# A change to a kernel

A Trainium2 kernel in Tile. Each change is traced through the code before it is run; then its result is given, and at the end why.

## The inputs

From the reference program:

~~~python
D_MODEL = 1024
BATCH = 1
SEQ = 1024
DEPTH = 1
PLE_DIM = 256
ATTN_HEADS = 8
ATTN_KV_HEADS = 2
ATTN_HEAD_DIM = 64
ATTN_GROUPS = ATTN_HEADS // ATTN_KV_HEADS
WINDOW = 128
ATTN_BLOCK = 128
ROPE_THETA = 10000.0
DN_HEADS = 4
DN_HEAD_DIM = 128
DN_CONV = 4
DN_CHUNK = 64
D_FF = 4 * D_MODEL
EPS = 1e-6
ATTN_Q = ATTN_HEADS * ATTN_HEAD_DIM
ATTN_KV = ATTN_KV_HEADS * ATTN_HEAD_DIM
DN_W = DN_HEADS * DN_HEAD_DIM
MIX_WIDTH = ATTN_Q + DN_W
SPLIT_SIZES = (ATTN_Q, ATTN_KV, ATTN_KV, DN_W, DN_W, DN_W, DN_W, DN_HEADS, DN_HEADS)
D_IN = sum(SPLIT_SIZES)
CONV_CH = 3 * DN_W
CHUNK = 64
N_META = 16
Q_BLOCK = 128
CONV_W = 256
CONV_K = 3
MLA_HEADS = 8
QK_NOPE = 64
QK_ROPE = 32
QK_HEAD = QK_NOPE + QK_ROPE
V_HEAD = 64
MLA_W = MLA_HEADS * V_HEAD
Q_RANK = 256
KV_RANK = 128
RET_HEADS = 4
RET_HEAD = 64
RET_W = RET_HEADS * RET_HEAD
D_MIX = CONV_W + MLA_W + RET_W
IN_SPLITS = (CONV_W, CONV_W, CONV_W, CONV_W, Q_RANK, KV_RANK, QK_ROPE, MLA_W, RET_W, RET_W, RET_W, RET_W)
def setup_inputs(seed=0):
    out = dict(first_inputs(seed))
    for name, value in second_inputs(seed + 1).items():
        if name != "x":
            out[name + "_2"] = value
    return out
def setup_inputs(seed=0):
    import zlib
    import numpy as np
    out = dict(_drawn_inputs(seed))
    spreads = {}
    factors = {'norm_mix': 3.377,
     'dn_norm': 5.652,
     'sinks': 8.0,
     'norm_mlp': 2.946,
     'norm_ple': 173.474,
     'conv_b_2': 33.397,
     'q_a_norm_2': 8.0,
     'kv_a_norm_2': 8.0,
     'q_norm_2': 8.0,
     'k_norm_2': 8.0,
     'ret_norm_2': 14.861}
    for name, (base, spread) in spreads.items():
        noise = np.random.default_rng([zlib.crc32(name.encode()), seed]).standard_normal(out[name].shape)
        drawn = base * np.exp(spread * noise) if base else spread * noise
        out[name] = __import__('jax').numpy.asarray(drawn.astype(out[name].dtype))
    for name, factor in factors.items():
        out[name] = (out[name] * factor).astype(out[name].dtype)
    return out
~~~

## The kernel

This version passes the check below. Parts that the changes do not touch are left out, as marked.

~~~python
import math
from contextlib import ExitStack
import numpy as np
import concourse.bass as bass
import concourse.tile as tile
from concourse import mybir
from concourse._compat import with_exitstack
F32 = mybir.dt.float32
F32R = mybir.dt.float32r
I32 = mybir.dt.int32
AF = mybir.ActivationFunctionType
ALU = mybir.AluOpType
AX = mybir.AxisListType
P = 128
D = 1024
NT = 1024
HT = 512
# ... lines 18 to 24 stand in the diff
HOLD1 = 4.0
HOLD2 = 2.0
WAIT0 = 8.0
NEG = -1e30
MAGIC = float(0x5F3759DF)
LOG1P = [2.0 / (2 * i + 1) for i in range(9)]
RET_G = [1.0 - 2.0 ** (-5 - h) for h in range(4)]
VEC = {}
CON = {}
def _cols(table, spec):
    at = 0
# ... lines 36 to 54 left out
def two_blocks_kernel(ctx: ExitStack, tc: tile.TileContext, a: dict, out: bass.AP):
    nc = tc.nc
    V, S, G, T = nc.vector, nc.scalar, nc.gpsimd, nc.tensor
    PS = bass.MemoryType.PSUM
# ... lines 59 to 66 left out
    def merge(*streams):
        live = [[g, w, 0.0, 0.0, None] for g, w in streams]
        while live:
            for s in live:
                if s[4] and s[4]():
                    s[4] = None
                    s[2] = max(s[2], s[1] * min([o[2] / o[1] for o in live if not o[4] and o is not s] or [0.0]))
            free = [s for s in live if not s[4] and s[3] <= clock[0]]
            if not free:
                s = min([s for s in live if not s[4]], key=lambda s: s[3])
                yield s[3] - clock[0]
                free = [s]
            s = min(free, key=lambda s: s[2] / s[1])
            at = clock[0]
            try:
                wait = next(s[0])
            except StopIteration:
                live.remove(s)
                continue
            s[2] += clock[0] - at
            s[3] = clock[0]
            if callable(wait):
                s[4] = wait
            elif isinstance(wait, tuple):
                s[1], s[2] = wait[0], s[2] * wait[0] / s[1]
            else:
                s[3] += wait or 0.0
            yield
    def weave(*streams):
        for _ in merge(*streams):
            pass
# ... lines 98 to 102 left out
    wp = ctx.enter_context(tc.tile_pool(name="wp", bufs=2))
    xp = ctx.enter_context(tc.tile_pool(name="xp", bufs=8))
    sm = ctx.enter_context(tc.tile_pool(name="sm", bufs=4))
    bks = ctx.enter_context(ExitStack())
    mx = bks.enter_context(tc.tile_pool(name="mx", bufs=2, space=PS))
    de = bks.enter_context(tc.tile_pool(name="de", bufs=2, space=PS))
    bk = bks.enter_context(tc.tile_pool(name="bk", bufs=4, space=PS))
# ... lines 110 to 126 left out
    def rsqrt(x, n, pool=None, rows=P):
# ... lines 128 to 133 left out
        for _ in range(3):
# ... lines 135 to 138 left out
    def bank(pool, tag, bufs):
        return lambda shape, name: pool.tile(shape, F32, tag=tag, name=name, bufs=bufs)
# ... lines 141 to 146 left out
        raw = wp.tile([P, n], F32, tag="raw", name="raw", padded_shape=[P, 1024], bufs=3)
        nc.sync.dma_start(raw, src)
        if dst is None:
            hi = wp.tile([P, n], F32R, tag="whi", name="whi", padded_shape=[P, 1024])
# ... lines 151 to 161 left out
    def new_x(pool=None):
        pool = pool or xp
        return ([pool.tile([P, HT], F32R, tag="xh", name="xh", bufs=8) for _ in range(KT)],
                [pool.tile([P, HT], F32R, tag="xl", name="xl", bufs=8) for _ in range(KT)])
    def load_x(src, x_pool, pool, tag, order=range(KT)):
        x = new_x(x_pool)
        for k in order:
            ld = pool.tile([P, HT], F32, tag=tag, name="ld", bufs=2)
            nc.sync.dma_start(ld, src[:, k, :])
            split(x[0][k], x[1][k], ld)
        return x
    def project_fm(src, x, emit, bank):
        hi, lo, raw = load_w(src, 1024)
        ps = bank([P, HT], "ps_fm")
# ... lines 176 to 178 left out
        emit(ps, raw)
    def project_steps(src, x, emit, bank):
        hi, lo, raw = load_w(src, 1024)
        ps = bank([P, HT], "ps_fm")
# ... lines 183 to 187 left out
        emit(ps, raw)
    def project_tm(srcs, n, x, emit, bank, order=(0, 1, 2, 3)):
        ps = [bank([P, n], "ps_tm") for _ in range(4)]
        for i in order:
            hi, lo, raw = load_w(srcs[i], 2 * n)
            for t in range(4):
                ts_ = slice(t * 128, t * 128 + 128)
                for kk in range(2):
                    k = 2 * i + kk
                    c = slice(kk * n, kk * n + n)
                    first, last = i == order[0] and kk == 0, i == order[3] and kk == 1
# ... lines 199 to 204 stand in the diff
        acc = pool.tile([P, HT], F32, tag="n_acc", name="n_acc", bufs=1)
        for k in range(KT):
            if k == 0:
                S.activation(acc, h[:, 0, :], AF.Square)
                continue
            sq = pool.tile([P, HT], F32, tag="n_sq", name="n_sq", bufs=2)
            S.activation(sq, h[:, k, :], AF.Square)
            V.tensor_tensor(acc, acc, sq, op=ALU.add)
        yield 4.0
        ss = bank([P, 4], "n_ss")
# ... lines 215 to 220 left out
        rb = bank([P, HT], "n_rb")
        for t in range(4):
            mm(rb[:, t * 128:t * 128 + 128], r[:, t:t + 1].to_broadcast([P, P]), ident, True, True)
        for k in range(KT):
# ... lines 225 to 229 left out
            split(dest[0][k], dest[1][k], u)
        yield 12.0 if plain is None else 6.0
    def split(hi, lo, x):
        S.activation(hi, x, AF.Copy)
        V.tensor_tensor(lo, x, hi.bitcast(F32), op=ALU.subtract)
    def out_mlp(half, h, yp, bank):
        yx = load_x(y_d[half], xp, yp, "rsq")
# ... lines 237 to 239 left out
        for f in range(8):
            project_fm(a["w_o"][f], yx,
                       lambda ps, raw, f=f: V.tensor_tensor(h[:, f, :], h[:, f, :], ps, op=ALU.add), bank)
            yield
        m = new_x()
        yield from norm(yp, h, vc("norm_mlp"), bank, dest=m)
        def up(g, ys):
            for i in range(4):
                yh = yp.tile([P, HT], F32R, tag="yh", name="yh", bufs=6)
                yl = yp.tile([P, HT], F32R, tag="yl", name="yl", bufs=6)
                def emit(ps, raw, yh=yh, yl=yl):
# ... lines 251 to 254 left out
                    split(yh, yl, q)
                project_fm(a["w_up"][4 * g + i], m, emit, bank)
                ys.append((yh, yl))
                yield
        def down(g, ys):
            for cb in range(4):
                hi, lo, _ = load_w(a["w_down"][g, cb], 1024)
                for f2 in range(2):
                    ps = bank([P, HT], "ps_dn")
# ... lines 264 to 269 left out
        prev = []
        yield from up(0, prev)
        for g in range(8):
            nxt = []
            if g < 7:
                yield from up(g + 1, nxt)
            yield from down(g, prev)
            prev = nxt
    def gate_final(half, h, gp, x_pool, bank):
        t0 = half * HT
        pT = [gp.tile([P, 2, HT], F32R, tag=f"pT{i}", name="pT") for i in range(2)]
        for t in range(4):
            pt_ = gp.tile([P, 256], F32, tag="p_in", name="p_in", bufs=1)
            nc.sync.dma_start(pt_, a["p"][t0 + t * 128:t0 + t * 128 + 128, :])
            pp = bank([P, 2, P], "p_pp")
            for k in range(2):
                trans(pp[:, k, :], pt_[:, k * 128:k * 128 + 128], ident)
            split(pT[0][:, :, t * 128:t * 128 + 128], pT[1][:, :, t * 128:t * 128 + 128], pp)
        yield
        gx = new_x(x_pool)
        yield from norm(gp, h, vc("norm_ple"), bank, dest=gx)
        for f in range(8):
            wph, wpl, _ = load_w(a["w_pp"][f], 256)
            pl = bank([P, HT], "ple_ps")
# ... lines 294 to 298 left out
            def emit(ps, raw):
# ... lines 300 to 303 left out
            project_fm(a["w_pg"][f], gx, emit, bank)
            yield
        yield from norm(gp, h, vc("norm_final"), bank, plain=h)
        u = new_x(x_pool)
        yield from norm(gp, h, vc("ln_w_2"), bank, dest=u)
# ... lines 309 to 311 left out
        for t in range(4 * half):
            for n in range(2):
                xo = gp.tile([P, HT], F32, tag="x_out", name="x_out", bufs=2)
                pp = bank([P, HT], "xo_pp")
# ... lines 316 to 322 left out
    with ExitStack() as c1:
        md = c1.enter_context(tc.tile_pool(name="md", bufs=1))
        c1a = ctx.enter_context(ExitStack())
        m1 = c1a.enter_context(tc.tile_pool(name="m1", bufs=1))
        c1p = m1.tile([P, NC1], F32, name="con1")
# ... lines 328 to 331 left out
        kT = m1.tile([P, 5 * P], F32, name="kT")
        halo = m1.tile([P, 12, 3], F32, name="halo")
        sink8 = m1.tile([P, 8], F32, name="sink8")
        V.tensor_scalar(sink8, vc("sinks"), 8.0, None, op0=ALU.mult)
        nea = md.tile([P, 4], F32, name="nea")
        S.activation(nea, vc("a_log"), AF.Exp)
        V.tensor_scalar(nea, nea, -1.0, None, op0=ALU.mult)
        l_d = [dr.tile([4, P, 4, P], F32, name=f"l_d{i}") for i in range(2)]
        t_d = [dr.tile([4, P, 4, P], F32, name=f"t_d{i}") for i in range(2)]
        zero = m1.tile([P, 4, P], F32, tag="a_y", name="zero")
        G.memset(zero, 0.0)
        for i in range(2):
            for c in range(4):
                G.dma_start(t_d[i][c], zero)
# ... lines 346 to 351 stand in the diff
            tmp = m1.tile([P, 10, 32], F32, tag="a_y", name="a_tmp")
            v3 = qkv[:, 0:640].rearrange("p (h d) -> p h d", d=64)
            r3 = rt.rearrange("p (h d) -> p h d", d=64)
            cs = bh(k1("cosA")[:, tg * 32:tg * 32 + 32], 10)
            sn = bh(k1("sinA")[:, tg * 32:tg * 32 + 32], 10)
            t1, t2, o1, o2 = v3[:, :, 0:32], v3[:, :, 32:64], r3[:, :, 0:32], r3[:, :, 32:64]
            G.tensor_tensor(o1, t1, cs, op=ALU.mult)
            G.tensor_tensor(tmp, t2, sn, op=ALU.mult)
            G.tensor_tensor(o1, o1, tmp, op=ALU.subtract)
            G.tensor_tensor(o2, t2, cs, op=ALU.mult)
            G.tensor_tensor(tmp, t1, sn, op=ALU.mult)
            G.tensor_tensor(o2, o2, tmp, op=ALU.add)
            return rt
        def attention_scores(half, t, qkv, rt, out_):
            tg = half * 4 + t
            vt = m1.tile([P, 2, 2, 64], F32R, tag="a_v", name="a_v", bufs=3)
            vhl[tg] = vt
            for g in range(2):
                src = qkv[:, 640 + 64 * g:704 + 64 * g]
                split(vt[:, g, g, :], vt[:, g, 1 - g, :], src)
            pq = mx.tile([P, HT], F32, tag="mx", name="a_pq")
            for j in range(4):
                trans(pq[:, j * 128:j * 128 + 128], rt[:, j * 128:j * 128 + 128], ident)
            pk = mx.tile([P, P], F32, tag="mx", name="a_pk")
            trans(pk, rt[:, 512:640], ident)
            qT = m1.tile([P, HT], F32, tag="a_qT", name="a_qT", bufs=2)
# ... lines 378 to 382 left out
            mxs = m1.tile([P, 8], F32, tag="a_mx", name="a_mx", bufs=2)
            den = m1.tile([P, 8], F32, tag="a_den", name="a_den", bufs=2)
            pr = {}
            for jp in range(2):
                sc = [mx.tile([P, 2, 256], F32, tag="mx", name="a_sc") for _ in range(2)]
                for jj in range(2):
                    j = 2 * jp + jj
                    for g in range(2):
                        rows = slice(64 * g, 64 * g + 64)
# ... lines 392 to 398 stand in the diff
                        V.tensor_tensor_reduce(
                            out=s[:, jj, lo_:], in0=sc[g][:, jj, lo_:], in1=k1("maskA")[:, lo_:], scale=1.0,
                            scalar=sink8[:, i:i + 1], op0=ALU.add, op1=ALU.max, accum_out=mxs[:, i:i + 1])
                    i0 = 4 * g + 2 * jp
                    V.tensor_scalar(mxs[:, i0:i0 + 2], mxs[:, i0:i0 + 2], -0.125, None, op0=ALU.mult)
                    for i in (i0, i0 + 1):
                        S.activation(pr[i][:, lo_:], pr[i][:, lo_:], AF.Exp, bias=mxs[:, i:i + 1],
                                     scale=0.125, accum_out=den[:, i:i + 1])
                yield
            es = m1.tile([P, 8], F32, tag="a_es", name="a_es", bufs=2)
# ... lines 409 to 414 left out
            out_.append(pr)
        def attention_values(half, t, pr):
            tg = half * 4 + t
            y32 = m1.tile([P, HT], F32, tag="a_y", name="a_y")
            tmp2 = m1.tile([P, HT], F32, tag="a_rt", name="a_y2", bufs=2)
            for g in range(2):
                parts = []
                for kb in range(2):
                    if kb == 0 and tg == 0:
                        continue
                    pp = mx.tile([P, HT], F32, tag="mx", name="a_pp")
                    for j in range(4):
                        trans(pp[:, j * 128:j * 128 + 128], pr[4 * g + j][:, kb * 128:kb * 128 + 128], ident)
                    ph = m1.tile([P, HT], F32R, tag="a_ph", name="a_ph", bufs=2)
                    pl = m1.tile([P, HT], F32R, tag="a_pl", name="a_pl", bufs=2)
                    split(ph, pl, pp)
                    parts += [(vhl[tg - 1 + kb][:, g].rearrange("p a d -> p (a d)"), ph),
                              (vhl[tg - 1 + kb][:, g].rearrange("p a d -> p (a d)"), pl)]
                po = mx.tile([P, HT], F32, tag="mx", name="a_po")
                for n, (l, r) in enumerate(parts):
                    mm(po, l, r, n == 0, n == len(parts) - 1)
                own, oth = slice(64 * g, 64 * g + 64), slice(64 - 64 * g, 128 - 64 * g)
                S.activation(tmp2[own], po[oth], AF.Copy)
                V.tensor_tensor(y32[own], po[own], tmp2[own], op=ALU.add)
                yield
            G.dma_start(y_d[half][:, 0:4, t * 128:t * 128 + 128], y32.rearrange("p (j q) -> p j q", j=4))
# ... lines 441 to 479 left out
        def conv_silu(half, f, ps, gt):
            acc = m1.tile([P, HT], F32, tag="c_a", name="c_a", bufs=3)
            th = m1.tile([P, HT], F32, tag="c_t", name="c_t", bufs=3)
# ... lines 483 to 494 left out
            if f < 8:
                S.activation(acc, th, AF.Square)
                def sums():
                    ps_ = bk.tile([P, 4], F32, tag="bk", name="c_ss")
                    for t in range(4):
                        mm(ps_[:, t:t + 1], acc[:, t * 128:t * 128 + 128], ones[:, 0:1], True, True)
                    V.tensor_copy(gt["ss"][:, f // 4, :, f % 4], ps_)
                late.append(sums)
        def delta_scales(gt):
            ss = gt["ss"].rearrange("p n c h -> p (n c h)")
# ... lines 505 to 510 left out
            V.tensor_tensor(vbf, sk, gt["beta"], op=ALU.mult)
            V.scalar_tensor_tensor(cc, vbf, -1.0, sk, op0=ALU.mult, op1=ALU.mult)
            V.tensor_scalar(vbf, vbf, 0.5, None, op0=ALU.mult)
            V.tensor_tensor(nce, cc, gt["eg"], op=ALU.mult)
            gt.update(sq=sq, cc=cc, nce=nce, vbf=vbf)
# ... lines 516 to 519 left out
        def delta_pre(half, c, gt):
            v4 = lambda x: x.rearrange("p (h d) -> p h d", h=4)
            qT, kT2 = load_qk(half, c)
            e = md.tile([P, 4, P], F32, tag="d_e", name="d_e", bufs=2)
            G.dma_start(e, gt["gct"][4 * c:4 * c + 4, :].unsqueeze(0).to_broadcast([P, 4, P]))
            for h in range(4):
                S.activation(e[:, h, :], e[:, h, :], AF.Abs, bias=gt["gc"][:, 4 * c + h:4 * c + h + 1], scale=-1.0)
            S.activation(e, e, AF.Exp, scale=-1.0)
            e1 = md.tile([P, 4, P], F32, tag="d_e1", name="d_e1")
            G.tensor_tensor(e1, e, bh(tril, 4), op=ALU.mult)
            G.tensor_tensor(e, e, bh(triu, 4), op=ALU.mult)
            pkk = de.tile([P, 4, P], F32, tag="de", name="d_pkk")
            pkq = de.tile([P, 4, P], F32, tag="de", name="d_pkq")
            for h in range(4):
                mm(pkk[:, h, :], kT2[:, h, :], kT2[:, h, :], True, True)
            for h in range(4):
                mm(pkq[:, h, :], kT2[:, h, :], qT[:, h, :], True, True)
            L = md.tile([P, 4, P], F32, tag="d_L", name="d_L", bufs=4)
            for h in range(4):
                V.scalar_tensor_tensor(L[:, h, :], pkk[:, h, :], gt["cc"][:, 4 * c + h:4 * c + h + 1], e1[:, h, :],
                                       op0=ALU.mult, op1=ALU.mult)
            G.dma_start(l_d[half][c], L)
            at = md.tile([P, HT], F32, tag="d_at", name="d_at", bufs=4)
            V.tensor_tensor(v4(at), pkq, e, op=ALU.mult)
            return dict(at=at, L=L)
        def delta_solve(half, pre):
            xt = md.tile([64, 32, 32], F32, tag="d_qk", name="f_x", bufs=2)
            tm = md.tile([64, HT], F32, tag="d_e1", name="f_t")
            def diag(m, b):
                return m[32 * b:32 * b + 32, :, 32 * b:32 * b + 32].rearrange("r h c -> h r c")
# ... lines 550 to 565 stand in the diff
                dt = md.tile([P, 4, P], F32, tag="d_dt", name="d_dt")
                V.transpose(dt.rearrange("p h c -> p (h c)"), dd.rearrange("p h c -> p (h c)"))
                Lo = pre[c]["L"]
                for b in range(4):
                    bs = slice(32 * b, 32 * b + 32)
                    G.memset(Lo[bs, :, bs], 0.0)
                def four(l, r, name):
                    p_ = de.tile([P, 4, P], F32, tag="de", name=name)
                    for h in range(4):
                        mm(p_[:, h, :], l[:, h, :], r[:, h, :], True, True)
                    return p_
                pn = four(dt, Lo, "s_pn")
                pnt = four(Lo, dt, "s_pnt")
                N = md.tile([P, 4, P], F32, tag="s_N", name="s_N")
                S.activation(N, pn, AF.Copy)
                y = md.tile([P, 4, P], F32, tag="s_y", name="s_y", bufs=2)
                V.tensor_tensor(y, pnt, bh(ident, 4), op=ALU.add)
                for _ in range(2):
# ... lines 584 to 592 stand in the diff
            qT, kT2 = load_qk(half, c)
            vT = md.tile([P, 4, P], F32, tag="d_e", name="d_v", bufs=2)
            G.dma_start(vT, qkv_d[half][:, 8:12, c * 128:c * 128 + 128])
            pk = de.tile([P, 4, P], F32, tag="de", name="d_pk")
            for h in range(4):
                trans(pk[:, h, :], kT2[:, h, :], ident)
            kd = md.tile([P, HT], F32, tag="d_kd", name="d_kd", bufs=2)
            V.tensor_tensor(v4(kd), pk, bc(gt["kdf"][:, i4], 128), op=ALU.mult)
            pv = de.tile([P, 4, P], F32, tag="de", name="d_pv")
# ... lines 602 to 604 left out
            V.tensor_tensor(v4(vb), pv, bc(gt["vbf"][:, i4], 128), op=ALU.mult)
            pr.update(qT=qT, kT2=kT2, kd=kd, vb=vb, sq=gt["sq"][:, i4], nce=gt["nce"][:, i4])
        def delta_scan(half, c, gt, pr, gz):
# ... lines 608 to 633 left out
            else:
                for h in range(4):
                    V.scalar_tensor_tensor(S1[:, hs[h]], S0[:, hs[h]], gt["egl"][:, 4 * c + h:4 * c + h + 1], pst[:, hs[h]],
# ... lines 637 to 644 left out
            else:
# ... lines 646 to 648 left out
                V.tensor_tensor(v4(o), v4(pqs), bc(gt["eg"][:, i4], 128), op=ALU.mult)
# ... lines 650 to 667 left out
        def gate_z(ps):
            th = m1.tile([P, HT], F32, tag="c_t", name="z_t", bufs=3)
            S.activation(th, ps, AF.Tanh, scale=0.5)
            gz = md.tile([P, HT], F32, tag="z_g", name="z_g", bufs=4)
            V.scalar_tensor_tensor(gz, th, 1.0, ps, op0=ALU.add, op1=ALU.mult)
            V.scalar_tensor_tensor(gz.rearrange("p (h d) -> p h d", h=4), gz.rearrange("p (h d) -> p h d", h=4), 0.5,
                                   bh(vc("dn_norm"), 4), op0=ALU.mult, op1=ALU.mult)
            return gz
        def project1(half):
            t0 = half * HT
# ... lines 678 to 685 stand in the diff
                        nc.sync.dma_start(xs[i][n], a["x"][t0 + t * 128:t0 + t * 128 + 128, n * HT:n * HT + HT])
                        sq = m1.tile([P, HT], F32, tag="c_t", name="x_sq", bufs=3)
                        S.activation(sq, xs[i][n], AF.Square, accum_out=ms[:, t, n:n + 1])
                cs = slice(tp * 256, tp * 256 + 256)
                for kq in range(4):
                    pp = bk.tile([P, 2, 2, P], F32, tag="bk", name="x_pp")
                    for kk in range(2):
                        k = 2 * kq + kk
                        for i in range(2):
                            trans(pp[:, kk, i, :], xs[i][k // 4][:, (k % 4) * 128:(k % 4) * 128 + 128], ident)
                        (S.copy if kk else V.tensor_copy)(xr[k][:, cs], pp[:, kk].rearrange("p t q -> p (t q)"))
            r4 = m1.tile([P, 4], F32, tag="x_ms", name="x_ms", bufs=2)
            V.tensor_tensor(r4, ms[:, :, 0], ms[:, :, 1], op=ALU.add)
            V.tensor_scalar(r4, r4, 1.0 / D, EPS, op0=ALU.mult, op1=ALU.add)
            r = rsqrt(r4, 4)
            rb = bk.tile([P, HT], F32, tag="bk", name="x_rb")
# ... lines 702 to 758 stand in the diff
        ha, ha_end = pool_at("ha", "right")
        h0 = ha.tile([P, KT, HT], F32, name="h0")
        for _ in out_mlp(0, h0, yp, bank(bk, "bk", 4)):
            pass
    bks.close()
    pm, _ = pool_at("pm")
    con2 = pm.tile([P, NC2], F32, name="con2")
    nc.scalar.dma_start(con2, a["con2"])
    def k2(name, rows=P):
# ... lines 768 to 789 left out
    def meta_norm(tp, b):
        xm = [tp.tile([16, HT], F32, tag="x_out", name="xm", bufs=2) for _ in range(2)]
        ss = tp.tile([P, 2], F32, name="m_ss")[:16]
# ... lines 793 to 798 left out
        r = rsqrt(ss[:, 0:1], 1, tp, rows=16)
# ... lines 800 to 805 left out
    def meta_product(p_, raw, m, cols=slice(0, 16)):
        for k in range(KT):
            mm(p_, raw[:, k * m:k * m + m], um[:, k, cols], k == 0, k == KT - 1)
    def latents(half, u, st, lt, b):
        cT = [st.tile([P, 3, HT], F32R, name=f"cT{i}") for i in range(2)]
        sqs = []
        for n in range(3):
            gn = vc("lat_g")[:, n:n + 1]
            def emit(ps, raw):
                sq = st.tile([P, HT], F32, tag="kn", name="l_sq", bufs=2)
                S.activation(sq, ps, AF.Square)
                sqs.append(sq)
# ... lines 818 to 821 left out
                if n == 2 and half == 0:
                    pc = b([P, 16], "pc")
                    meta_product(pc, raw, 128)
                    ck = st.tile([P, 2, 16], F32, name="ckm")
                    ckm = [st.tile([P, 16], F32R, name=f"ckm{i}") for i in range(2)]
                    S.activation(ck[:, 0, :], pc, AF.Square)
                    V.tensor_scalar(ck[:, 1, :], pc, gn, None, op0=ALU.mult)
                    split(ckm[0], ckm[1], ck[:, 1, :])
                    lt["ckm"], lt["sqm"] = ckm, ck[:, 0, :]
            project_fm(a["w_lat"][n], u, emit, b)
            yield
        w64 = st.tile([P, KT, 64], F32R, tag="sq", name="w64")
        raw = load_w(a["w_kr"], 256, (w64[:, :, 0:32], w64[:, :, 32:64]), "p (k c) -> p k c")[2]
# ... lines 835 to 838 left out
        kf = st.tile([64, HT + 16], F32, tag="sq", name="kf")
# ... lines 840 to 852 left out
        ms = st.tile([P, 9], F32, name="l_ms")
# ... lines 854 to 860 left out
        lt["r"] = rsqrt(ms, 9, st)
# ... lines 862 to 866 left out
        kr = st.tile([P, 5, 5, 32], F32, name="kr")
# ... lines 868 to 873 left out
        skr = st.tile([P, 5], F32, name="skr")
# ... lines 875 to 885 left out
    def kv_tile(st, rows, ck, rkv, kr, skr, vdram, kcol, b1, b2):
        kv = [b1([P, 4, P], "kv_ps")[:rows] for _ in range(2)]
# ... lines 888 to 893 left out
        vdst = st.tile([P, 8, 64], F32, tag="kv_v", name="kv_v")[:rows]
        kn = st.tile([P, 8, 96], F32, tag="kn", name="kv_kn", bufs=2)[:rows]
# ... lines 896 to 899 left out
        sq = st.tile([P, 8, 96], F32, tag="sq", name="kv_sq")[:rows, :, 0:64]
        ss = st.tile([P, 8], F32, tag="ss", name="kv_ss", bufs=2)[:rows]
# ... lines 902 to 904 left out
        r = rsqrt(ss, 8, st, rows=rows)
        V.tensor_tensor(kn[:, :, 0:64], kn[:, :, 0:64], bc(r, 64), op=ALU.mult)
        G.tensor_tensor(kn[:, :, 64:96], bh(kr, 8), bc(r, 32), op=ALU.mult)
        def turn():
            kT = st.tile([96, 8, P], F32, tag="kT", name="kv_kT")[:, :, :rows]
# ... lines 910 to 916 left out
    def q_tile(st, half, t, cT, rq, b1, b2):
        tg = half * 4 + t
        ts_ = slice(t * 128, t * 128 + 128)
        pq = [b1([P, 4, 96], "q_ps") for _ in range(2)]
# ... lines 921 to 927 left out
        qn = st.tile([P, 8, 96], F32, tag="kn", name="q_n", bufs=2)
        for n in range(2):
            S.activation(qn[:, 4 * n:4 * n + 4, :], pq[n], AF.Copy, scale=rq)
        ss = st.tile([P, 8], F32, tag="ss", name="q_ss", bufs=2)
        sq = st.tile([P, 8, 96], F32, tag="sq", name="q_sq")
# ... lines 933 to 935 left out
        r = rsqrt(ss, 8, st)
        qr = st.tile([P, 2, 8, 32], F32, tag="kv_v", name="q_r")
# ... lines 938 to 941 left out
        def turn():
            qT = st.tile([96, 8, P], F32, tag="kT", name="q_T")
# ... lines 944 to 951 left out
    def heads(half, u, side, b, b1, b2):
        st, st_end = pool_at(f"st{half}", side)
        lt = {}
        yield from latents(half, u, st, lt, b)
        yield from mla_gates(half, u, st, b)
        turn = None
        for name, n in (("w_ukv", 512), ("w_uq", 768)):
            for i in range(2):
                lt_w[i] = st.tile([P, 1536], F32R, tag=f"lw{i}", name="lw")
# ... lines 961 to 964 left out
            if name == "w_ukv" and half == 0:
                tiles.append((kv_tile, (st, 16, lt["ckm"], lt["r"][:16, 8:9], lt["kr"][:16, 4, :], lt["skr"][:16, 4:5],
                                        vm_d.rearrange("h p d -> p h d"), 0, b1, b2)))
            for t in range(4):
                tg = half * 4 + t
                if name == "w_ukv":
                    ck = [c[:, 2, t * 128:t * 128 + 128] for c in lt["cT"]]
                    tiles.append((kv_tile, (st, P, ck, lt["r"][:, 4 + t:5 + t], lt["kr"][:, t, :], lt["skr"][:, t:t + 1],
                                            v_d[:, :, tg, :].rearrange("h p d -> p h d"), 16 + tg * 128, b1, b2)))
                else:
                    tiles.append((q_tile, (st, half, t, lt["cT"], lt["r"][:, t:t + 1], b1, b2)))
            for fn, args in tiles:
                nxt = fn(*args)
# ... lines 978 to 981 left out
                turn = nxt
# ... lines 983 to 986 left out
    def mla_gates(half, u, st, b):
        for f in range(4):
            def emit(ps, raw):
                th = st.tile([P, HT], F32, tag="kn", name="mz_t", bufs=2)
# ... lines 991 to 993 left out
            yield from project_steps(a["w_f2"][8 + f], u, emit, b)
            yield
    def conv_mixer(half, u, m2, b):
        for f in range(2):
# ... lines 998 to 1026 left out
            for i, emit in ((0, emit_x), (2, emit_c), (1, emit_b), (3, emit_z)):
                yield from project_steps(a["w_f2"][2 * i + f], u, emit, b)
                yield
    def retention(half, u, rp, b, b1):
# ... lines 1031 to 1039 left out
        for n in range(8):
            def emit(ps, raw):
# ... lines 1042 to 1052 left out
            got = []
            yield from project_steps(a["w_ret"][n], u, lambda ps, raw: got.append(emit(ps, raw)), b)
            x = got[0]
# ... lines 1056 to 1061 left out
            elif n < 6:
# ... lines 1063 to 1109 left out
        for t in range(4):
            ts_ = slice(t * 128, t * 128 + 128)
            sc = rp.tile([P, 2, 2, P], F32, tag="r_sc", name="r_sc", bufs=2)
            ps = [b1([P, 2, P], "r_psc") for _ in range(2)]
# ... lines 1114 to 1121 left out
            px = [b1([P, 2, 64], "r_px") for _ in range(2)]
# ... lines 1123 to 1158 left out
    def mla_scores(am, job, bs):
        half, pr_, qh, kh = job["half"], job["pr"], job["qh"], job["kh"]
        parts = job["parts"] = {}
        for i in range(2):
# ... lines 1163 to 1171 left out
            for ci, (s, e) in enumerate(cuts):
# ... lines 1173 to 1180 left out
                prs.append(pr)
# ... lines 1182 to 1198 left out
    def mla_values(am, job, bt):
        tg, pr_, parts, po = job["half"] * 4 + 2 * job["pr"], job["pr"], job["parts"], job["po"]
        tiles = [-1, tg + 1] + list(range(tg + 1))
# ... lines 1202 to 1210 left out
        for g0 in range(0, len(tiles), 2):
# ... lines 1212 to 1214 left out
            for n, kt in enumerate(tiles[g0:g0 + 2]):
# ... lines 1216 to 1220 left out
                split(hi[:rows, n, i0 * 128:], lo[:rows, n, i0 * 128:], pp[:rows, n, i0 * 128:])
                ph[kt] = (hi[:rows, n, i0 * 128:], lo[:rows, n, i0 * 128:], i0)
            yield
            if g0 >= LAG:
                for _ in range(2):
# ... lines 1226 to 1233 left out
    def mla(half, am, bs, bt, bo):
        nv = 4 * half + 4
        nk = 16 + HT * (half + 1)
        prev = None
        def finish(job):
            yield from mla_values(am, job, bt)
# ... lines 1240 to 1249 left out
        for h in range(8):
# ... lines 1251 to 1267 left out
            split(vh[:, 0:nv, e, :], vh[:, 0:nv, 1 - e, :], vr[:, 0:nv, :])
            split(vmh[:, e, :], vmh[:, 1 - e, :], vr[0:16, nv, :])
            po = None
            for pr_ in range(2):
                job = dict(half=half, h=h, pr=pr_, qh=qh, kh=kh, vh=vh, vmh=vmh, o32=o32, tmp=tmp, mz=mz)
                streams = [(mla_scores(am, job, bs), 1.0)]
                if prev is not None:
                    streams.append((finish(prev), 1.0))
                yield from merge(*streams)
# ... lines 1277 to 1279 left out
                prev = job
        yield from finish(prev)
        yield
    def out_fm(half, pool, b):
        t0 = half * HT
        yx = load_x(y2_d[half], None, pool, "r_x")
        yield
        for f in range(8):
            xr = pool.tile([P, HT], F32, tag="r_sc", name="xr", bufs=2)
            nc.sync.dma_start(xr, x1_d[half][:, f, :])
            yield from project_steps(a["w_of"][f], yx, lambda ps, raw: V.tensor_tensor(xr, xr, ps, op=ALU.add), b)
# ... lines 1291 to 1298 left out
    def out_tm(half, pool, b):
        t0 = half * HT
        yx = load_x(y2_d[half], None, pool, "r_x", (0, 1, 6, 7, 2, 3, 4, 5))
        for g in range(2):
            gs = slice(g * 512, g * 512 + 512)
            xr = [pool.tile([P, 2, HT], F32, tag=tag, name="xr") for tag in (("r_zg", "r_v"), ("r_kd", "r_o"))[g]]
            for n in range(2):
                nc.sync.dma_start(xr[n], x1_d[half][n * 256:n * 256 + 256, gs].rearrange("(t p) c -> p t c", p=128))
            def emit(t, ps):
# ... lines 1308 to 1314 stand in the diff
    pools = {}
    def first_half():
        xs, xs_end = pool_at("xs")
        gp, gp_end = pool_at("gp0")
        meta_norm(gp, mxb)
        yield
        yield from gate_final(0, h0, gp, xs, sidb)
        gp_end()
        ha_end()
        yield from heads(0, ux[0], None, sidb, mxb, mxb)
        rp, rp_end = pool_at("rt0")
        yield from conv_mixer(0, ux[0], rp, sidb)
        yield from retention(0, ux[0], rp, sidb, mxb)
        rp_end()
        xs_end()
        flags["xs"] = True
        am, am_end = pool_at("am0")
        yield from mla(0, am, mxb, sidb, pob)
# ... lines 1333 to 1335 left out
    def second_half():
        h1 = hb.tile([P, KT, HT], F32, name="h1")
        yield from out_mlp(1, h1, yp, bulk)
        yp_end()
        gp, gp_end = pool_at("gp1", "right")
        yield from gate_final(1, h1, gp, None, bulk)
        gp_end()
        hb_end()
        pools["bp"] = pool_at("bp", "right")[0]
        yield lambda: "xs" in flags
        yield from heads(1, ux[1], "right", bulk, bulk, bulk)
        yield lambda: "mla0" in flags
        am = pool_at("am", "right")[0]
        yield from mla(1, am, mxb, sidb, pob)
    def fill():
        yield lambda: "bp" in pools
        bp = pools["bp"]
        yield from retention(1, ux[1], bp, bulk, bulk)
        yield from conv_mixer(1, ux[1], bp, bulk)
        yield lambda: "mla0" in flags
        yield (W3,)
        yield from out_fm(0, bp, bulk)
    nth = [0]
    def mxsb(shape, name):
# ... lines 1360 to 1366 stand in the diff
def _tm(w, n):
    g = w.shape[1] // n
    return np.ascontiguousarray(w.reshape(4, 2, 128, g, n).transpose(3, 0, 2, 1, 4)).reshape(g, 4, 128, 2 * n)
def _pc(v):
    return np.ascontiguousarray(v.reshape(-1, 128).T)
def _rows(v):
    return np.broadcast_to(v[None, :], (128, v.shape[0]))
def _rope(pos, dim):
    inv = (1.0 / (np.float32(10000.0) ** (np.arange(0, dim, 2, dtype=np.float32) / np.float32(dim)))).astype(np.float32)
# ... lines 1376 to 1379 left out
def _constants():
# ... lines 1381 to 1388 left out
    for h in (0, 2, 1, 3):
        m = np.float64(RET_G[h]) ** np.abs(c - p)
        retm.append(np.where(p // 64 <= c // 64, m, 0.0) * 0.125)
# ... lines 1392 to 1399 left out
    ct, st = cr.T[i % 32], sr.T[i % 32] * sgn
    rtab = np.stack([np.stack([t[:, 16 + 512 * h:528 + 512 * h] for t in (ct, st)], axis=1) for h in range(2)])
# ... lines 1402 to 1406 left out
    c2 = np.concatenate([rgq[:, [0, 2, 1, 3]], rgk, rgm, rgs, _tiles(cm[16:]), _tiles(sm[16:]), head(cm), head(sm),
                         perm, ct[:, :16], st[:, :16]], axis=1).astype(f)
    return c0, c1, c2, np.concatenate(retm, axis=1).astype(f), rtab.astype(f)
def _arrays(i):
# ... lines 1411 to 1413 left out
    at = np.concatenate([q, w[:, 512:768], w[:, 2816:2824]], axis=1)
# ... lines 1415 to 1438 left out
    arrays = {
        "x": i["x"][0], "p": i["p"][0, 0], "meta": i["meta_tokens_2"],
        "w_at": _tm(at, 388), "w_dn": _fm(w[:, 768:2304]), "w_dz": _tm(w[:, 2304:2816], 512)[0],
# ... lines 1442 to 1444 left out
        "w_f2": _fm(np.concatenate([w2[:, 0:1024], w2[:, 1440:1952]], axis=1)), "w_ret": _fm(ret), "w_out": _tm(i["w_out_2"][0], 512), "w_of": _fm(i["w_out_2"][0]),
# ... lines 1446 to 1461 left out
def kernel(**inputs):
    from concourse.bass_utils import run_bass_kernel_spmd as run
# ... lines 1464 to 1467 left out
~~~

## The check

Each version is built for the chip and then run in the instruction-level simulator with its race detector on. The run must end, and the outputs must be finite and agree with the reference within bounds. A version can fail by a data race, a semaphore race, a deadlock, NaN or inf, wrong values, a read of memory that it has not written, or a refusal by the build. The simulator fills memory that was never written with NaN and refuses most reads of bytes that still belong to an earlier tile. Tile gives a tile its slot at its first write; tiles of one tag take their slots in the order in which the code first writes them, while other ready work may be reordered; a deadlock over slots is found when the kernel is built.

## Change 1, to the kernel above

~~~diff
--- before.py
+++ after.py
@@ -18,7 +18,14 @@
 KT = 8
 EPS = 1e-6
 LAG = 4
+XB = 4
+AB = 8
 W1 = 0.4
+WA = 0.5
+WD = 0.5
+DH1 = 8.0
+DH2 = 20.0
+DH3 = 10.0
 NBK = 3
 W2 = 0.5
 W3 = 1.0
@@ -199,6 +206,7 @@
                     mm(ps[t], x[0][k][:, ts_], hi[:, c], first, False)
                     mm(ps[t], x[0][k][:, ts_], lo[:, c], False, False)
                     mm(ps[t], x[1][k][:, ts_], hi[:, c], False, last)
+            yield
         for t in range(4):
             emit(t, ps[t])
     def norm(pool, h, gain, bank, dest=None, plain=None):
@@ -346,6 +354,7 @@
         vhl = {}
         late = []
         state = {"S": None}
+        got1 = {}
         def attention_rope(half, t, qkv):
             tg = half * 4 + t
             rt = m1.tile([P, 640], F32, tag="a_rt", name="a_rt", bufs=2)
@@ -392,7 +401,7 @@
                         mm(sc[g][:, jj, lo_:], qT[rows, j * 128:j * 128 + 128],
                            kT[rows, t * 128 + lo_:t * 128 + 256], True, True)
                 for g in range(2):
-                    s = m1.tile([P, 2, 256], F32, tag="a_pr", name="a_pr", bufs=8)
+                    s = m1.tile([P, 2, 256], F32, tag="a_pr", name="a_pr", bufs=AB)
                     for jj in range(2):
                         i = 4 * g + 2 * jp + jj
                         pr[i] = s[:, jj, :]
@@ -550,16 +559,19 @@
             for c in range(4):
                 for b in range(4):
                     G.dma_start(xt[16 * c + 4 * b:16 * c + 4 * b + 4], diag(l_d[half][c], b))
+            yield DH1
             for j in range(1, 31):
                 n = 31 - j
                 tv = tm[:, 0:n * j].rearrange("p (a b) -> p a b", b=j)
                 V.tensor_tensor(tv, xt[:, j + 1:, j:j + 1].to_broadcast([64, n, j]),
                                 xt[:, j:j + 1, 0:j].to_broadcast([64, n, j]), op=ALU.mult)
                 V.tensor_tensor(xt[:, j + 1:, 0:j], xt[:, j + 1:, 0:j], tv, op=ALU.add)
+            yield DH2
             V.memset(xt.rearrange("p r c -> p (r c)")[:, 0:1024:33], 1.0)
             for c in range(4):
                 for b in range(4):
                     G.dma_start(diag(t_d[half][c], b), xt[16 * c + 4 * b:16 * c + 4 * b + 4])
+            yield DH3
             for c in range(4):
                 dd = md.tile([P, 4, P], F32, tag="d_dd", name="d_dd", bufs=2)
                 G.dma_start(dd, t_d[half][c])
@@ -584,9 +596,11 @@
                     py = four(N, y, "s_py")
                     y = md.tile([P, 4, P], F32, tag="s_y", name="s_y", bufs=2)
                     V.tensor_tensor(y, py, bh(ident, 4), op=ALU.add)
+                    yield
                 pt = four(dd, y, "s_pt")
                 S.activation(Lo, pt, AF.Copy)
                 pre[c]["tt"] = Lo
+                yield
         def delta_kv(half, c, gt, pr):
             v4 = lambda x: x.rearrange("p (h d) -> p h d", h=4)
             i4 = slice(4 * c, 4 * c + 4)
@@ -678,8 +692,8 @@
             xr = [xp.tile([P, HT], F32, tag="xl", name="x_raw", bufs=8) for _ in range(KT)]
             ms = m1.tile([P, 4, 2], F32, tag="x_ss", name="x_ss", bufs=2)
             for tp in range(2):
-                tag = ("x_in", "a_pr")[tp]
-                xs = [[m1.tile([P, HT], F32, tag=tag, name="x_in", bufs=4 if tp == 0 else 8) for _ in range(2)] for _ in range(2)]
+                tag = "x_in"
+                xs = [[m1.tile([P, HT], F32, tag=tag, name="x_in", bufs=XB) for _ in range(2)] for _ in range(2)]
                 for i in range(2):
                     t = 2 * tp + i
                     for n in range(2):
@@ -702,57 +716,82 @@
             for t in range(4):
                 mm(rb[:, t * 128:t * 128 + 128], r[:, t:t + 1].to_broadcast([P, P]), ident, True, True)
             u = new_x()
+            yield
             for k in range(KT):
                 xk = xr[k]
                 nc.sync.dma_start(x_d[half][:, k, :], xk)
                 uk = m1.tile([P, HT], F32, tag="c_t", name="x_u", bufs=3)
                 V.scalar_tensor_tensor(uk, rb, vc("norm_mix")[:, k:k + 1], xk, op0=ALU.mult, op1=ALU.mult)
                 split(u[0][k], u[1][k], uk)
+            gzs = {}
             qkv = [m1.tile([P, 776], F32, tag="qkv", name="qkv", bufs=4) for _ in range(4)]
             for g in range(2):
                 def emit(t, ps, g=g):
                     (V.tensor_copy if g else S.copy)(qkv[t][:, 388 * g:388 * g + 388], ps)
-                project_tm([a["w_at"][g, i] for i in range(4)], 388, u, emit, bank(bk, "bk", 4))
+                yield from project_tm([a["w_at"][g, i] for i in range(4)], 388, u, emit, bank(bk, "bk", 4))
+            got1[half] = [None, gzs, qkv]
             ba = m1.tile([P, 4, 8], F32, tag="ba", name="ba", bufs=2)
             for t in range(4):
                 G.tensor_copy(ba[:, t, :], qkv[t][:, 768:776])
             gt = gates(half, ba)
+            got1[half][0] = gt
+            flags1.add(f"q{half}")
+            yield
             gt["ss"] = md.tile([P, 2, 4, 4], F32, tag="d_ss", name="d_ss", bufs=2)
-            rt = attention_rope(half, 0, qkv[0])
-            prev = None
-            for t in range(4):
-                nxt = attention_rope(half, t + 1, qkv[t + 1]) if t < 3 else None
-                got = []
-                weave((attention_scores(half, t, qkv[t], rt, got), 1.0),
-                      *([(attention_values(half, t - 1, prev), 1.0)] if t else []))
-                rt, prev = nxt, got[0]
-            weave((attention_values(half, 3, prev), 1.0))
             for hh in range(4):
                 for w_ in range(3):
                     f = 4 * w_ + hh
                     project_fm(a["w_dn"][f], u, lambda ps, raw, f=f: conv_silu(half, f, ps, gt), bank(bk, "bk", 4))
                     if len(late) > 1:
                         late.pop(0)()
+                    yield
             for fn in late:
                 fn()
             late.clear()
-            gzs = {}
-            project_tm([a["w_dz"][i] for i in range(4)], 512, u, lambda t, ps: gzs.__setitem__(t, gate_z(ps)),
+            flags1.add(f"k{half}")
+            yield
+            yield from project_tm([a["w_dz"][i] for i in range(4)], 512, u, lambda t, ps: gzs.__setitem__(t, gate_z(ps)),
                        bank(bk, "bk", 4))
-            return gt, gzs
-        def delta(half, gt, gzs):
+            flags1.add(f"p{half}")
+            yield
+        def attention(half):
+            yield lambda: f"q{half}" in flags1
+            qkv = got1[half][2]
+            rt = attention_rope(half, 0, qkv[0])
+            prev = None
+            for t in range(4):
+                nxt = attention_rope(half, t + 1, qkv[t + 1]) if t < 3 else None
+                got = []
+                yield from merge((attention_scores(half, t, qkv[t], rt, got), 1.0),
+                      *([(attention_values(half, t - 1, prev), 1.0)] if t else []))
+                rt, prev = nxt, got[0]
+            yield from merge((attention_values(half, 3, prev), 1.0))
+        def delta(half):
+            yield lambda: f"k{half}" in flags1
+            gt = got1[half][0]
             delta_scales(gt)
-            pre = [delta_pre(half, c, gt) for c in range(4)]
-            delta_solve(half, pre)
+            pre = []
+            for c in range(4):
+                pre.append(delta_pre(half, c, gt))
+                yield 2.0
+            yield from delta_solve(half, pre)
+            yield lambda: f"p{half}" in flags1
+            gzs = got1[half][1]
             for c in range(2):
                 delta_kv(half, c, gt, pre[c])
+                yield
             for c in range(4):
                 delta_scan(half, c, gt, pre[c], gzs[c])
+                yield 2.0
                 if c < 2:
                     delta_kv(half, c + 2, gt, pre[c + 2])
-        for half in range(2):
-            gt, gzs = project1(half)
-            delta(half, gt, gzs)
+                    yield
+        flags1 = set()
+        got1 = {}
+        def chain(fn):
+            for half in range(2):
+                yield from fn(half)
+        weave((chain(project1), 1.0), (chain(attention), WA), (chain(delta), WD))
         c1a.close()
         hb, hb_end = pool_at("hb", "right")
         yp, yp_end = pool_at("yp", "right")
@@ -1308,7 +1347,7 @@
                 x = xr[t // 2][:, t % 2, :]
                 V.tensor_tensor(x, x, ps, op=ALU.add)
                 nc.sync.dma_start(out[t0 + t * 128:t0 + t * 128 + 128, gs], x)
-            project_tm([a["w_out"][g, i] for i in range(4)], 512, yx, emit, b, (0, 3, 1, 2))
+            yield from project_tm([a["w_out"][g, i] for i in range(4)], 512, yx, emit, b, (0, 3, 1, 2))
     b2p = bks.enter_context(tc.tile_pool(name="b2p", bufs=1, space=PS))
     bulk, sidb, mxb, pob = (bank(b2p, *tb) for tb in (("bk", NBK), ("sb", 2), ("mx", 2), ("po", 4 - NBK)))
     flags = {}
@@ -1360,7 +1399,8 @@
         nth[0] += 1
         return (mxb, sidb)[nth[0] % 2](shape, name)
     weave((second_half(), 1.0), (first_half(), W1), (fill(), W2))
-    out_tm(1, pools["bp"], mxsb)
+    for _ in out_tm(1, pools["bp"], mxsb):
+        pass
 def _fm(w):
     k, n = w.shape
     return np.ascontiguousarray(w.reshape(k // 128, 128, n // 128, 128).transpose(2, 1, 0, 3)).reshape(n // 128, 128, k)
~~~

### Trace

1. Hunks in order.
 - Constants `XB = 4`, `AB = 8`, `WA`, `WD`, `DH1..3`.
 - `project_tm` gains a `yield` per `i` and becomes a generator; its 4 PSUM tiles live across yields.
 - `got1 = {}` appears near `state`.
 - `a_pr` takes `bufs=AB`, still 8.
 - `delta_solve` gains timed yields and yields in the `c` loop.
 - `project1` loads `x` only through tag `x_in` with 4 slots, no longer through `a_pr`.
 - `project1` yields, publishes `got1[half]`, sets flags `q`, `k`, `p`. Attention moves into `attention(half)`; `delta(half)` waits on flags.
 - Three chains are woven. `out_tm` becomes a generator and is drained by a `for`.

2. Is every call of `project_tm` and `delta_solve` still executed? The printed callers are the two in `project1`, both `yield from`, and the one in `out_tm`, `yield from` as well. `delta_solve` has `yield from delta_solve(half, pre)`. `out_tm` is called once, under `for _ in out_tm(...)`. No generator is created and dropped.

3. Names. `flags1` and the second `got1` are assigned before `weave`; generator bodies only start on `next`, so both are bound. `got1[half] = [None, gzs, qkv]` precedes `flags1.add(f"q{half}")`, and slot 0 receives `gt` before that flag. `gt["ss"]` is added before `k`, and `delta` reads `got1[half][0]` after `k`. `gzs` is filled by the `w_dz` emits before `p`, and `delta` indexes `gzs[c]` only after `p`. The late closures write `gt["ss"]`, and `late` is emptied before `k`, so `delta_scales` reads written sums.

4. Can `merge` take the minimum of an empty list? `project1` never yields a callable, so while it lives one stream is not waiting. On its end `live.remove(s)` and `continue` return to the loop top, where `p1`, `k1`, `q1` are all set and the callables clear. Inner merges in `attention` contain only streams with plain yields. A yielded `2.0` or `DH1` goes to `s[3] += wait or 0.0`. That is sound.

5. `x_in`: `tp=0` writes four tiles of [P,512], `tp=1` writes four more, each waiting for a transposed predecessor. The readers of the first four are the `trans` lines and the squares, none depending on `tp=1`. In half 1 the same occurs. 4 slots suffice, and `a_pr` now belongs to attention alone. No space grows.

6. Tag `xl` carries `x_raw` and `u[1]`, 8 slots. `u[1][k]` is first written in `split` after `uk` and the `x_d` DMA read `xr[k]`, so slot k frees in turn. Half 1's `x_raw` needs half 0's low parts, last read by `w_dz` of half 0, earlier in the same stream. The new yields change nothing here.

7. `qkv`, 4 slots, across streams. Half 1's four tiles are first written by `project1(1)`, possibly coded before `attention(0)` has coded its last reads. Does that close a cycle? The old tiles are released by rope and by `split(vt...)` in attention. Those need `a_rt`, `a_y`, `a_v`, `a_qT`, `a_pr` and PSUM tag `mx`, none printed in `project1`. So the half-1 write waits, attention goes on, and the wait ends. The four `bk` banks stay held meanwhile, but printed attention lines take only `mx`.

8. Attention's own slots. `a_rt` has 2: `rt0`, `rt1`, then `rt2` after `scores0` read `rt0`; during t=1 `tmp2` needs `rt1`, read at the start of `scores(1)`, which does not need `tmp2`. For t=3, `nxt` is None. Order is that of the former `weave`. `mx` tiles `sc`, `pp`, `po` are all written and read between two yields, so two banks suffice even if another stream takes `mx` between yields.

9. Delta's own slots: `d_e1` with one slot goes from `e1` to `f_t` only after all four `delta_pre`; `d_L` and `d_at` have 4 slots for four chunks; `s_y` 2; `de` tiles are consumed before each yield: `py` feeds `y` before the new `yield`, `pt` feeds `Lo` before its own. All these tags are printed only in the delta chain, in the former order.

10. PSUM held across yields: `x_rb`, one `bk` bank, written before the new `yield` and read after it; and the four `ps_tm`, which take all of `bk`. Suspicion: in `project1(1)` the `w_dz` emits call `gate_z`, whose `z_g` (4 slots) needs half 0's gates released by `delta_scan(0, c)`. If that scan took `bk` after those four banks in code order, a cycle would close: banks wait for `z_g`, `z_g` for the scan, the scan for `bk`. The scan's PSUM allocations are in left-out lines. The printed delta tiles all use `de`. It also needs delta(0) to be uncoded by then: half 1 first passes 2×96 matmuls for `qkv` and 12×24 for `w_dn`, 480 in all mostly 512 or 388 wide, while the delta chunks need some tens each of 128 columns at half weight. Delta(0) should be coded before; this remains a risk, not a shown fault.

11. Tiles through `rsqrt`: `project1`'s `r` is in `sm`, 4 slots; those of `delta_scales` and the scans are in `md`. `project1`'s own `r` is used up by the `rb` matmuls before the next yield. Whether `sq`, `sk` keep a long-lived `rsqrt` tile is in left-out lines.

12. `gt`: `d_ss` has 2 slots, `ba` 2; other gate tiles are left out. A single-slot one would make `gates(1)` wait for `delta(0)`, which does not depend on half 1 in the printed lines.

13. DRAM order. `qkv_d`, `l_d`, `t_d`, `y_d`, `x_d` are indexed by half. Attention writes `y_d` rows 0:4. Delta reads `qkv_d[half]` after `k`, so the writers are coded before the readers and Tile sees the dependence. The state `S`, `vhl` and `kT` each have one chain as owner, halves in order. `halo` and `late` stay in project. `c1a.close()` follows the weave, so no tile outlives its pool.

14. PSUM accumulation: `project_tm` sets first on `i == order[0] and kk == 0`. Each `ps[t]` is its own [P,388] or [P,512] tile in its own bank. The Trainium skill's PSUM page says a start flag clears bits over the bank it writes; other streams write other banks while these are held, so partial sums survive the yields.

15. Weighing: no printed line is wrong or reads ahead of its writer. The riskiest new access is `gate_z` of half 1 against the scan of half 0 with `bk` full, which the printed `de` tags and the late position of `w_dz` most probably close. A pass is expected, with a slot deadlock as the main alternative.

Verdict before the run: it passes the check (chance of passing: 73 in 100).

### Result

The version passed the check.

## Why change 1 passed

A near version deadlocked:

~~~text
DeadlockException: Deadlock detected!
Tile a_v_1613 (needed by I-1614, InstActivation from kernel.py::236) is waiting for a slot of tag 'a_v' (without tag= or offset=, a tile's tag is its name) of pool 'm1' (bufs=3); all of that tag's slots are held by a_v_1315, a_v_1389, a_v_1494.
Tile a_pr_1412 (needed by I-1413, InstCustomDveAnt from kernel.py::403) is waiting for a slot of tag 'a_pr' (without tag= or offset=, a tile's tag is its name) of pool 'm1' (bufs=4); all of that tag's slots are held by a_pr_1338, a_pr_1344, a_pr_1356, a_pr_1362.
[cut]
~~~

From that version to this one (the hunks that bear on the fault; 9 others are left out):

~~~diff
--- before.py
+++ after.py
@@ -20,7 +20,11 @@
 LAG = 4
 XB = 4
-AB = 4
+AB = 8
 W1 = 0.4
-ORDER = "p0 a0 d0 p1 a1 d1".split()
+WA = 0.5
+WD = 0.5
+DH1 = 8.0
+DH2 = 20.0
+DH3 = 10.0
 NBK = 3
 W2 = 0.5
@@ -742,26 +763,34 @@
                 nxt = attention_rope(half, t + 1, qkv[t + 1]) if t < 3 else None
                 got = []
-                weave((attention_scores(half, t, qkv[t], rt, got), 1.0),
+                yield from merge((attention_scores(half, t, qkv[t], rt, got), 1.0),
                       *([(attention_values(half, t - 1, prev), 1.0)] if t else []))
                 rt, prev = nxt, got[0]
-            weave((attention_values(half, 3, prev), 1.0))
-        def delta(half, gt, gzs):
+            yield from merge((attention_values(half, 3, prev), 1.0))
+        def delta(half):
+            yield lambda: f"k{half}" in flags1
+            gt = got1[half][0]
             delta_scales(gt)
-            pre = [delta_pre(half, c, gt) for c in range(4)]
-            delta_solve(half, pre)
+            pre = []
+            for c in range(4):
+                pre.append(delta_pre(half, c, gt))
+                yield 2.0
+            yield from delta_solve(half, pre)
+            yield lambda: f"p{half}" in flags1
+            gzs = got1[half][1]
             for c in range(2):
                 delta_kv(half, c, gt, pre[c])
+                yield
             for c in range(4):
                 delta_scan(half, c, gt, pre[c], gzs[c])
+                yield 2.0
                 if c < 2:
                     delta_kv(half, c + 2, gt, pre[c + 2])
-        for st in ORDER:
-            half = int(st[1])
-            if st[0] == "p":
-                got1[half] = project1(half)
-            elif st[0] == "d":
-                delta(half, *got1[half][:2])
-            else:
-                attention(half, got1[half][2])
+                    yield
+        flags1 = set()
+        got1 = {}
+        def chain(fn):
+            for half in range(2):
+                yield from fn(half)
+        weave((chain(project1), 1.0), (chain(attention), WA), (chain(delta), WD))
         c1a.close()
         hb, hb_end = pool_at("hb", "right")
~~~

The near version breaks at the `a_pr` slots. Each `attention_scores` call writes four tiles under that tag (two `jp` by two `g`), and `attention_values` reads them one tile-step later. So the four of t-1 are still held while t writes its own; `AB = 8` covers both.

The near version had `AB = 4`. Its message shows `a_pr_1412` waiting with `bufs=4` while four earlier tiles hold all slots. The four held ids lie between `a_v_1315` and `a_v_1389`, and `a_pr_1412` lies between `a_v_1389` and `a_v_1494`. Each `attention_scores` call makes one `a_v` tile before its `a_pr` tiles, so the held four are one call's and the waiting tile is the next call's first: t=0 and t=1.

In the merge, scores go first. Two `a_sc` tiles take both `mx` banks and are freed only by `V.tensor_tensor_reduce`, whose output is the waiting `a_pr`. The t=0 tiles are freed only by the transposes into `a_pp`, which is also `mx` and is written later. By the printed code that closes the cycle; the part of the message shown names no `mx` tile. `a_v_1613`, waiting with three slots held, likely follows from the blocked values.

With eight slots, the merge of t=1 codes all of values(0) before scores(2) asks for those slots again. The rule comes from the message (a tag's slots all held) and the stated order of first writes.

On a chip. No chip run of this version is shown, and a pass in the simulator leaves that open.

The trace in hindsight. The trace reached the pass, but step 8, which lists attention's own slots, leaves out `a_pr`, the tag on which the near version deadlocked; steps 1, 5 and 7 mention it, with eight slots kept and the tag left to attention alone, but none counts its slots for two sets of tiles. Step 8's "two banks suffice" holds with those eight slots, since with four the `a_sc` readers cannot run. Step 10's open doubt about `gate_z` against the scan is settled for this order by the pass. Its 2×96 plus 12×24 = 480 is right if `project_fm` issues 24, which is left out; its pace argument is a guess, because `clock` is not printed. Steps 7, 11, 12 and 13 also rest partly on left-out lines.

To carry over. When two stages are merged so that one writes new tiles while the other still reads the previous set, count the slots of each shared tag for both sets, and check whether the reader needs a PSUM slot queued behind the writer.
